# A change to a kernel

A Trainium2 kernel in raw Bass. Each change is traced through the code before it is run; then its result is given, and at the end why.

## The inputs

From the reference program:

~~~python
D_MODEL = 1024
BATCH = 1
SEQ = 512
DEPTH = 1
CHUNK = 64
N_META = 16
Q_BLOCK = 128
EPS = 1e-6
GLA_HEADS = 4
GLA_DK = 64
GLA_DV = 128
GLA_GATE_RANK = 16
GLA_TAU = 16.0
GLA_QK = GLA_HEADS * GLA_DK
GLA_VW = GLA_HEADS * GLA_DV
MLA_HEADS = 4
MLA_Q_RANK = 256
MLA_KV_RANK = 128
MLA_NOPE = 128
MLA_ROPE = 64
MLA_V = 128
MLA_OUT = MLA_HEADS * MLA_V
ROPE_BASE = 10000.0
D_MIX = GLA_VW + MLA_OUT
IN_WIDTHS = (GLA_QK, GLA_QK, GLA_VW, GLA_VW, GLA_GATE_RANK, MLA_Q_RANK, MLA_KV_RANK, MLA_ROPE)
D_IN = sum(IN_WIDTHS)
N_GROUPS = 8
EXPERTS_PER_GROUP = 8
N_EXPERTS = N_GROUPS * EXPERTS_PER_GROUP
TOP_K = 2
D_EXPERT = 512
MOE_BLOCK = 128
HG_HEADS = 8
HG_DK = 64
HG_DV = 64
HG_WIDTH = HG_HEADS * HG_DK
CONV_WIDTH = 512
CONV_K = 3
N_BRANCH = 2
PEER_HEADS = 8
PEER_NKEYS = 128
PEER_N = PEER_NKEYS * PEER_NKEYS
PEER_QDIM = 256
PEER_HALF = PEER_QDIM // 2
PEER_TOPK = 16
PEER_BLOCK = 128
IN_SPLITS = [HG_WIDTH] * 4 + [CONV_WIDTH] * 3 + [N_BRANCH * D_MODEL]
def setup_inputs(seed=0):
    out = dict(first_inputs(seed))
    for name, value in second_inputs(seed + 1).items():
        if name != "x":
            out[name + "_2"] = value
    return out
def setup_inputs(seed=0):
    import zlib
    import numpy as np
    out = dict(_drawn_inputs(seed))
    spreads = {}
    factors = {'mla_q_norm': 4.65,
     'mla_kv_norm': 3.791,
     'router_group_b': 11.61,
     'router_expert_b': 12.656,
     'hg_lb_logits_2': 4.142,
     'hg_out_norm_g_2': 12.171,
     'norm_final_g_2': 23.859,
     'gla_b_a': 3.236,
     'gla_out_norm': 6.238,
     'ffn_norm': 3.574,
     'norm_ffn_g_2': 10.805}
    for name, (base, spread) in spreads.items():
        noise = np.random.default_rng([zlib.crc32(name.encode()), seed]).standard_normal(out[name].shape)
        drawn = base * np.exp(spread * noise) if base else spread * noise
        out[name] = __import__('jax').numpy.asarray(drawn.astype(out[name].dtype))
    for name, factor in factors.items():
        out[name] = (out[name] * factor).astype(out[name].dtype)
    return out
~~~

## The kernel

This version passes the check below. Parts that the changes do not touch are left out, as marked.

~~~python
from contextlib import ExitStack
import numpy as np
import concourse.bass as bass
from concourse import mybir
F32 = mybir.dt.float32
U32 = mybir.dt.uint32
I32 = mybir.dt.int32
ACT = mybir.ActivationFunctionType
ALU = mybir.AluOpType
AX = mybir.AxisListType
P = 128
D = 1024
KD = D // P
SEQ = 512
META = 16
L = META + SEQ
NT = SEQ // P
EPS = 1e-6
CHUNK = 64
MAIN = slice(META, L)
PIECES = (slice(0, META), MAIN)
GLA_H, GLA_DK, GLA_DV, GLA_TAU, GATE_RANK = 4, 64, 128, 16.0, 16
MLA_H, NOPE, ROPE, MLA_V = 4, 128, 64, 128
N_GROUPS, PER_GROUP, D_EXPERT = 8, 8, 512
N_EXPERTS = N_GROUPS * PER_GROUP
KE = D_EXPERT // P
SLOTS = 64
SPILL = (2 * SEQ - 1) // SLOTS
MOE_BLOCKS = N_EXPERTS + SPILL + 1
HG_H, HG_D = 8, 64
# ... lines 31 to 37 stand in the diff
    at = 0
    for name, width in names:
        VEC[name] = slice(at, at + width)
        at += width
    return at
VEC_W = _vec([("mix", KD), ("ffn", KD), ("final", KD), ("mix2", KD), ("ffn2", KD), ("final2", KD),
              ("qn", 2), ("kvn", 1), ("gla_out", GLA_H), ("b_a", 2), ("hg_out", KH),
              ("lb0", KH), ("lb1", KH), ("conv", 3 * KH)])
class Chain:
    def __init__(self, engine, sem):
        self.engine, self.sem, self.n = engine, sem, 0
    def __call__(self, instruction):
        self.n += 1
        instruction.then_inc(self.sem, 1)
        self.engine.wait_ge(self.sem, self.n)
class Core:
    def __init__(self, nc, stack):
        self.nc, self.stack = nc, stack
        self.psum = stack.enter_context(nc.psum_tensor("psum", [P, 8, 512], F32))
        self.sems = []
    def sem(self, name):
        self.sems.append(self.nc.alloc_semaphore(name=name))
        return self.sems[-1]
    def lasting(self, name):
# ... lines 62 to 66 left out
    def sb(self, name, shape, dt=F32):
        return self.stack.enter_context(self.nc.sbuf_tensor("sb_" + name, shape, dt))
    def stage(self, name):
        return Stage(self, name)
class Stage:
    def __init__(self, core, name):
        self.core, self.name = core, name
# ... lines 74 to 78 left out
    def sb(self, name, shape, dt=F32):
        return self.stack.enter_context(self.core.nc.sbuf_tensor(f"{self.name}_{name}", shape, dt))
    def sem(self, name):
        return self.core.sem(f"{self.name}_{name}")
def norm(core, name, src, dst, gain, dim, pieces=(slice(0, SEQ),)):
    nc, ps = core.nc, core.psum
    nk = src.shape[1]
    width = src.shape[2]
    with core.stage(name) as st:
        sq = st.sb("sq", [P, nk, width])
        mean = st.sb("mean", [P, width])
        inv = st.sb("inv", [P, width])
        rs = st.sb("rs", [P, width])
        sq_ready, ss_ready = st.sem("sq"), st.sem("ss")
        inv_ready, rs_ready, own = st.sem("inv"), st.sem("rs"), st.sem("own")
        with nc.Block() as block:
            @block.scalar
            def _(act):
                for k in range(nk):
                    act.activation(sq[:, k], src[:, k], ACT.Square).then_inc(sq_ready, 1)
# ... lines 99 to 109 left out
            def _(dve):
# ... lines 111 to 115 left out
                dve.reciprocal(inv[:], mean[:]).then_inc(inv_ready, 1)
# ... lines 117 to 120 left out
U = 4
class Weights:
    def __init__(self, core):
        self.tiles = core.sb("tiles", [P, U, KD, P])
        self.rows = core.sb("rows", [P, KD, 512])
        self.ready = [core.lasting(f"tiles{u}") for u in range(U)]
        self.summed = [core.lasting(f"summed{u}") for u in range(U)]
        self.rows_ready, self.rows_free = core.lasting("rows"), core.lasting("rows_free")
        self.turns, self.loads = 0, 0
def first_tiles(core, sp, w):
    nk = w.shape[2]
    for u in range(U):
        if core.w.turns:
            sp.wait_ge(core.w.summed[u], core.w.turns)
        sp.dma_start(core.w.tiles[:, u, 0:nk], w[u]).then_inc(core.w.ready[u], 16)
def rows_ahead(core, sp, w):
    if core.w.loads:
        sp.wait_ge(core.w.rows_free, core.w.loads)
    sp.dma_start(core.w.rows[:], w).then_inc(core.w.rows_ready, 16)
    core.w.loads += 1
def project(core, name, w, rhs, n_tiles, pieces, finish, on_vector=False, following=None):
    nc, ps = core.nc, core.psum
    nk = rhs.shape[1]
    turns, done = n_tiles // U, core.w.turns
    wb, w_ready, summed = core.w.tiles, core.w.ready, core.w.summed
    assert n_tiles % U == 0
    core.w.turns += turns
    with core.stage(name) as st:
        out_free = [st.sem(f"free{u}") for u in range(U)]
        with nc.Block() as block:
            @block.sync
            def _(sp):
                with sp.Fori(0, turns - 1) as t:
                    for u in range(U):
                        sp.wait_ge(summed[u], t + (done + 1))
                        sp.dma_start(wb[:, u, 0:nk], w[t * U + (U + u)]).then_inc(w_ready[u], 16)
                if following is not None:
                    first_tiles(core, sp, following)
            @block.tensor
            def _(pe):
                with pe.Fori(0, turns) as t:
                    for u in range(U):
                        pe.wait_ge(w_ready[u], 16 * t + (16 * done + 16))
                        pe.wait_ge(out_free[u], t)
                        for b, c in enumerate(pieces):
                            for k in range(nk):
                                last = nc.tensor.matmul(ps[:, u + 4 * b, 0:c.stop - c.start], wb[:, u, k],
                                                        rhs[:, k, c], start=k == 0, stop=k == nk - 1)
                        last.then_inc(summed[u], 1)
            def empty(engine):
                with engine.Fori(0, turns) as t:
                    for u in range(U):
                        engine.wait_ge(summed[u], t + (done + 1))
                        for b, c in enumerate(pieces):
                            last = finish(engine, t * U + u, ps[:, u + 4 * b, 0:c.stop - c.start], c)
                        last.then_inc(out_free[u], 1)
            if on_vector:
                @block.vector
                def _(dve):
                    empty(dve)
            else:
                @block.scalar
                def _(act):
                    empty(act)
def setup(core, A):
    nc = core.nc
    core.h = core.sb("h", [P, KD, L])
    core.ones = core.sb("ones", [P, P])
    core.ident = core.sb("ident", [P, P])
    core.vec = core.sb("vec", [P, VEC_W])
    loaded = core.sem("setup_loaded")
    with nc.Block() as block:
        @block.sync
        def _(sp):
            sp.dma_start(core.h[:], A["xT"]).then_inc(loaded, 16)
            first_tiles(core, sp, A["w_in"])
            sp.dma_start(core.vec[:], A["vectors"]).then_inc(loaded, 16)
            sp.dma_start(core.ident[:], A["ident"]).then_inc(loaded, 16)
            rows_ahead(core, sp, A["w_v"])
            sp.wait_ge(loaded, 48)
# ... lines 201 to 203 left out
def by_token(core, name, w, xn, out, tiles, extra=None, ahead=None):
    nc, ps = core.nc, core.psum
    nk, width = w.shape[1], w.shape[2]
    wb, loads = core.w.rows, core.w.loads
    with core.stage(name) as st:
        extra_ready, summed = st.sem("w"), st.sem("sum")
# ... lines 210 to 212 left out
        with nc.Block() as block:
# ... lines 214 to 220 left out
            def _(pe):
                pe.wait_ge(core.w.rows_ready, 16 * loads)
                for i, c0, n in tiles:
# ... lines 224 to 226 left out
                    last.then_inc(summed, 1)
                if extra:
# ... lines 229 to 233 left out
                    last.then_inc(summed, 1)
            @block.scalar
            def _(act):
                for j, (i, c0, n) in enumerate(tiles):
                    act.wait_ge(summed, j + 1)
                    last = act.activation(out[0:n, i], ps[0:n, i, 0:width], ACT.Copy)
                last.then_inc(core.w.rows_free, 1)
                if extra:
                    act.wait_ge(summed, len(tiles) + 1)
                    for b, c in enumerate(extra[2]):
                        act.activation(extra[1][:, c], ps[0:m, 6 + b, 0:c.stop - c.start], ACT.Copy)
def gla(core, A, zT, v, a_low, y, consts, loaded, ahead):
    nc, ps, vec, ident = core.nc, core.psum, core.vec, core.ident
    PAIRS, NC = 2, SEQ // CHUNK
    with core.stage("gla") as st:
# ... lines 249 to 255 left out
        gate_ps, lsig, decay = st.sem("gate"), st.sem("lsig"), st.sem("decay")
        acts, dves, logit_ready = st.sem("acts"), st.sem("dves"), st.sem("logit")
        b_ready, e_ready, k_ready = st.sem("b"), st.sem("e"), st.sem("k")
        kt_ps, kt_ready, u_ps, state_ready = st.sem("ktps"), st.sem("kt"), st.sem("u"), st.sem("state")
        s_ps, s_ready, o_ps = st.sem("sps"), st.sem("s"), st.sem("o")
        sq_ready, ss_ps, rs_ready, inv_ready, silu_ready = (
            st.sem(n) for n in ("sq", "ss", "rs", "inv", "silu"))
# ... lines 263 to 265 left out
        with nc.Block() as block:
# ... lines 267 to 270 left out
            def _(pe):
                pe.wait_ge(loaded, 48)
# ... lines 273 to 285 left out
                for p in range(PAIRS):
                    if p:
                        pe.wait_ge(state_ready, p)
                    for j in range(NC):
                        if j == 0:
                            rows, tile = slice(0, META), NT
                        else:
                            rows, tile = slice(CHUNK * ((j - 1) % 2), CHUNK * ((j - 1) % 2) + CHUNK), (j - 1) // 2
# ... lines 294 to 297 left out
                for i in range(NT):
# ... lines 299 to 305 left out
                    last.then_inc(s_ps, 1)
# ... lines 307 to 323 left out
            def _(act):
# ... lines 325 to 332 left out
                act.activation(ed[:], t1[:], ACT.Exp, scale=1.0 / GLA_TAU).then_inc(e_ready, 1)
                act.activation(zT[:, 4:8], zT[:, 4:8], ACT.Silu).then_inc(silu_ready, 1)
                act.wait_ge(k_ready, 1)
                for h in range(GLA_H):
                    act.wait_ge(o_ps, h + 1)
                    act.activation(t1[:, h // 2, 0:SEQ] if h % 2 == 0 else t2[:, h // 2, 0:SEQ],
                                   ps[:, h], ACT.Square).then_inc(sq_ready, 1)
# ... lines 340 to 345 left out
            def _(dve):
                step = Chain(dve, dves)
                dve.wait_ge(gate_ps, 1)
                for p in range(PAIRS):
                    for j, c in enumerate(PIECES):
                        dve.tensor_scalar(kd[:, p, c], ps[:, 2 * p + j, 0:c.stop - c.start],
                                          vec[:, VEC["b_a"]][:, p:p + 1], None, ALU.add).then_inc(logit_ready, 1)
# ... lines 353 to 366 left out
                dve.sem_inc(b_ready, 1)
# ... lines 368 to 372 left out
                dve.sem_inc(k_ready, 1)
# ... lines 374 to 377 left out
                dve.sem_inc(kt_ready, 1)
                for p in range(PAIRS):
                    dve.wait_ge(u_ps, p + 1)
                    step(dve.tensor_copy(state[:, p, 0], update_at(0)))
                    for j in range(1, NC):
                        end = META + j * CHUNK - 1
# ... lines 384 to 394 left out
                for h in range(GLA_H):
                    mean = (b if h % 2 == 0 else ls)[:, h // 2, 0:SEQ]
# ... lines 397 to 407 left out
def mla(core, A, zT, y, consts, loaded):
    nc, ps, vec, ident = core.nc, core.psum, core.vec, core.ident
    SCALE = float(NOPE + ROPE) ** -0.5
    with core.stage("mla") as st:
# ... lines 412 to 420 left out
        q_ps, q_out, k_ps, k_out, v_ps, v_out = (st.sem(n) for n in ("qp", "qo", "kp", "ko", "vp", "vo"))
        r_ps, dves = st.sem("rp"), st.sem("dv")
# ... lines 423 to 480 left out
        stat = st.sb("stat", [P, 4, 16])
        s_ps, s_free, mx, ex, pn, t_ps, t_out, o_ps, o_out, dves2 = (
# ... lines 483 to 487 left out
        with nc.Block() as block:
            @block.tensor
            def _(pe):
                def scores(b):
                    h, i = work[b]
                    if b >= 2:
                        pe.wait_ge(ex, b - 1)
                    r = slice(64 * (h % 2), 64 * (h % 2) + 64)
                    qc = slice(P * i, P * (i + 1))
                    n = P * (i + 1)
                    base = scores_at(b)
                    for o, c in ((base, slice(0, META)), (base + META, slice(META, META + n))):
                        out = flat[:, o:o + c.stop - c.start]
                        nc.tensor.matmul(out, q[:, h, qc], kn[:, h, c], start=True, stop=False)
                        last = nc.tensor.matmul(out, q[r, 4 + h // 2, qc], kr[r, c], start=False, stop=True)
                    last.then_inc(s_ps, 1)
# ... lines 504 to 538 left out
            def _(act):
                def exponentials(b):
                    h, i = work[b]
                    n = META + P * (i + 1)
                    act.wait_ge(mx, b + 1)
                    if b >= 2:
                        act.wait_ge(t_ps, b - 1)
                    act.activation(prob[:, b % 2, 0:n], flat[:, scores_at(b):scores_at(b) + n], ACT.Exp,
                                   bias=stat[:, 1, b:b + 1], scale=SCALE,
                                   accum_out=stat[:, 2, b:b + 1]).then_inc(ex, 1)
# ... lines 549 to 587 left out
def add_projection(core, name, w, y, following=None):
# ... lines 589 to 591 left out
def route(core, A, t, T_rows, slot_tok, slots_u, gates, block_tok, spill):
    nc, ps, ident = core.nc, core.psum, core.ident
    NB = MOE_BLOCKS
    NS = SPILL + 1
    NR = N_GROUPS + N_EXPERTS
    with core.stage("route") as st:
# ... lines 598 to 600 left out
        rows = st.sb("rows", [P, NT, D])
        lg = st.sb("lg", [P, NT, NR])
        g8, gi = st.sb("g8", [P, NT, 8]), st.sb("gi", [P, NT, 8], U32)
        e8, ei = st.sb("e8", [P, NT, 8]), st.sb("ei", [P, NT, 8], U32)
# ... lines 605 to 608 left out
        ea, eo, er = st.sb("ea", [P, NT]), st.sb("eo", [P, NT]), st.sb("er", [P, NT])
        xf = st.sb("xf", [P, 2, NT])
        pick = st.sb("pick", [P, 2, NT, N_EXPERTS])
        both = st.sb("both", [P, NT, N_EXPERTS])
# ... lines 613 to 615 left out
        le, ex = st.sb("le", [P, NS, N_EXPERTS]), st.sb("ex", [P, NS + 1])
        loaded, log_ps, row_ps, row_free, row_out, saved = (st.sem(n) for n in ("ld", "lg", "rp", "rf", "ro", "sv"))
        own, a_in, a_out, pick_ready, rank_ps, slot_ready, zeroed = (
            st.sem(n) for n in ("own", "ai", "ao", "pk", "rk", "sr", "zd"))
# ... lines 620 to 748 left out
def experts(core, A, T_rows, Y_rows, block_tok, spill):
    nc, ps, ident = core.nc, core.psum, core.ident
    F, RING, PAIRS = D_EXPERT, 8, N_EXPERTS // 2
# ... lines 752 to 756 left out
    with core.stage("moe") as st:
        wr = st.sb("w", [P, RING, KD * F])
        idx = st.sb("idx", [S2, 1], U32)
# ... lines 760 to 765 left out
        landed = [st.sem(f"w{n}") for n in range(RING)]
        gathered = [st.sem(f"xg{u}") for u in range(2)]
        stored = [st.sem(f"ys{u}") for u in range(2)]
        used = [st.sem(n) for n in ("gate", "up", "down")]
# ... lines 770 to 891 left out
        with nc.Block() as block:
            @block.sync
            def _(sp):
                def body(b):
                    for half in range(2):
                        e = sp.value_load(spill[0:1, slice_of(b * 2 + half)], min_val=0, max_val=N_EXPERTS - 1)
                        for kind in range(3):
                            sp.wait_ge(used[kind], b + PAIRS)
                            sp.dma_start(wr[:, 2 * kind + half], source[kind][e]).then_inc(landed[2 * kind + half], 16)
                spilled(sp, body)
            @block.gpsimd
            def _(pool):
                def body(b):
                    pool.wait_ge(turned, b + PAIRS)
                    pool.tensor_copy(idx[:], block_tok[:, slice_of(b + PAIRS)]).then_inc(idx_ready, 1)
                    pool.wait_ge(idx_ready, b + 1)
                    pool.sem_inc(gate_pool, 1)
# ... lines 909 to 932 left out
            def _(act):
                def body(b):
# ... lines 935 to 937 left out
                    act.sem_inc(gate_act, 1)
# ... lines 939 to 941 left out
def combine(core, A, Y_flat, slots_u, gates):
    nc, ps, ident = core.nc, core.psum, core.ident
    with core.stage("comb") as st:
        g = st.sb("g", [P, 2, NT, D])
        own = st.sem("own")
        got = [st.sem(f"got{n}") for n in range(2 * NT)]
        mixed, t_ps, t_out = st.sem("mixed"), st.sem("tps"), st.sem("tout")
        with nc.Block() as block:
# ... lines 950 to 962 left out
            def _(dve):
                step = Chain(dve, own)
                for i in range(NT):
# ... lines 966 to 968 left out
                    dve.scalar_tensor_tensor(out=g[:, 0, i], in0=g[:, 0, i], scalar=gates[:, 0, i:i + 1],
                                             in1=g[:, 1, i], op0=ALU.mult, op1=ALU.add).then_inc(mixed, 1)
                for k in range(KD):
                    dve.wait_ge(t_ps, k + 1)
                    dve.tensor_tensor(core.h[:, k, MAIN], core.h[:, k, MAIN], ps[:, k], ALU.add).then_inc(t_out, 1)
            @block.tensor
            def _(pe):
                pe.wait_ge(mixed, NT)
# ... lines 977 to 994 left out
def hgrn(core, A, z, v, y):
    nc, ps, vec, ident = core.nc, core.psum, core.vec, core.ident
    NC = SEQ // CHUNK
    NL = len(LEVELS) + 1
    with core.stage("hg") as st:
# ... lines 1000 to 1005 left out
        F = st.sb("F", [P, 2, KH, SEQ])
        Q, K = st.sb("Q", [P, 2, KH, SEQ]), st.sb("K", [P, 2, KH, SEQ])
# ... lines 1008 to 1012 left out
        (loaded, acts, dves, pools, lb_in, lb_out, sig, forget, logf, b_ready, e_ready, k_ready, q_ready, kt_ps,
         kt_out, u_ps, state_ready, cleared, d_ready, f_ready, ql, kl, s_ps, s_out, o_ps, sq_ready, ss_ps, inv_ready,
         rs_ready, silu_g) = (st.sem(n) for n in (
             "ld", "act", "dve", "pool", "lbi", "lbo", "sig", "fg", "lf", "b", "e", "k", "q", "ktp", "kto", "u",
             "st", "cl", "d", "f", "ql", "kl", "sp", "so", "o", "sq", "ss", "inv", "rs", "sg"))
        with nc.Block() as block:
            @block.sync
            def _(sp):
                for dst, src in ((reset, "reset_main"), (mask[:], "level_masks"), (heads[:], "head_pairs")):
                    sp.dma_start(dst, A[src]).then_inc(loaded, 16)
# ... lines 1023 to 1025 left out
            def _(pool):
# ... lines 1027 to 1032 left out
                pool.sem_inc(cleared, 1)
                for n in range(NL - 1):
                    pool.wait_ge(f_ready, n + 1)
                    if n >= 2:
                        pool.wait_ge(s_ps, NT * (n - 1))
                    pool.tensor_tensor(K[:, n % 2], k, F[:, n % 2], ALU.mult).then_inc(kl, 1)
            @block.scalar
            def _(act):
# ... lines 1041 to 1044 left out
                act.sem_inc(q_ready, 1)
# ... lines 1046 to 1055 left out
                for p in range(KH):
                    act.wait_ge(o_ps, p + 1)
                    act.activation(Q[:, 0, p], ps[:, p], ACT.Square).then_inc(sq_ready, 1)
# ... lines 1059 to 1062 left out
            def _(dve):
# ... lines 1064 to 1068 left out
                dve.sem_inc(lb_in, 1)
# ... lines 1070 to 1077 left out
                dve.sem_inc(forget, 1)
# ... lines 1079 to 1081 left out
                dve.wait_ge(loaded, 48)
# ... lines 1083 to 1089 left out
                dve.sem_inc(b_ready, 1)
                def exponents(n):
# ... lines 1092 to 1099 left out
                    dve.sem_inc(d_ready, 1)
                def queries(n):
                    dve.wait_ge(f_ready, n + 1)
                    if n >= 2:
                        dve.wait_ge(s_ps, NT * (n - 1))
                    step(dve.tensor_tensor(Q[:, n % 2], q, F[:, n % 2], ALU.mult))
                    dve.sem_inc(ql, 1)
# ... lines 1107 to 1111 left out
                dve.sem_inc(k_ready, 1)
# ... lines 1113 to 1128 left out
                dve.sem_inc(state_ready, 1)
                for n in range(NL):
# ... lines 1131 to 1135 left out
                    for i in range(NT):
                        s = n * NT + i
                        dve.wait_ge(s_ps, s + 1)
                        for half in range(2):
                            dve.copy_predicated(att[:, i, half],
                                                mask[:, n:n + 1].to_broadcast([P, KH, P]),
                                                ps[:, 2 * (s % 4) + half].rearrange("p (h c) -> p h c", c=P)
                                                ).then_inc(s_out, 1)
# ... lines 1144 to 1154 left out
            def _(pe):
                pe.wait_ge(loaded, 48)
# ... lines 1157 to 1169 left out
                for n in range(NL):
# ... lines 1171 to 1173 left out
                    for i in range(NT):
                        s = n * NT + i
                        if s >= 4:
                            pe.wait_ge(s_out, 2 * (s - 3))
# ... lines 1178 to 1184 left out
                        last.then_inc(s_ps, 1)
                pe.wait_ge(s_out, 2 * NL * NT)
# ... lines 1187 to 1199 left out
def convolve(core, z, y):
    nc, w = core.nc, core.vec[:, VEC["conv"]]
    with core.stage("conv") as st:
        own = st.sem("own")
        with nc.Block() as block:
# ... lines 1205 to 1208 left out
            def _(dve):
# ... lines 1210 to 1212 left out
                for p in range(KH):
                    step(dve.tensor_scalar(y[:, p], u[:, p], w[:, 2 * KH + p:2 * KH + p + 1], None, ALU.mult))
                    for back in (1, 2):
                        tap = (2 - back) * KH + p
                        step(dve.scalar_tensor_tensor(out=y[:, p, back:], in0=u[:, p, 0:SEQ - back],
                                                      scalar=w[:, tap:tap + 1], in1=y[:, p, back:],
                                                      op0=ALU.mult, op1=ALU.add))
                step(dve.tensor_tensor(y[:], y[:], z[:, 0:KH], ALU.mult))
def second_mixer(core, A):
    with core.stage("mix2") as st:
        xn = st.sb("xn", [P, KD, SEQ])
        ya = st.sb("ya", [P, KH, SEQ])
        seq = (slice(0, SEQ),)
        norm(core, "n3", core.h[:, :, MAIN], core.h[:, :, MAIN], core.vec[:, VEC["final"]], D)
        norm(core, "n4", core.h[:, :, MAIN], xn, core.vec[:, VEC["mix2"]], D)
        with core.stage("mix2a") as s2:
            z, v = s2.sb("z", [P, 3 * KH, SEQ]), s2.sb("v", [P, NT, HG_W])
            project(core, "in2a", A["w_in2a"], xn, 3 * KH, seq,
                    lambda act, m, acc, c: act.activation(z[:, m], acc, ACT.Copy))
            by_token(core, "in2v", A["w_v2"], xn, v, [(i, P * i, P) for i in range(NT)])
            hgrn(core, A, z, v, ya)
        with core.stage("mix2b") as s2:
            z = s2.sb("z", [P, 28, SEQ])
            yb = s2.sb("yb", [P, KH, SEQ])
            project(core, "in2b", A["w_in2b"], xn, 28, seq,
                    lambda act, m, acc, c: act.activation(z[:, m], acc, ACT.Copy), following=A["w_bra"])
            convolve(core, z, yb)
            ga, gb = z[:, 12:20], z[:, 20:28]
            project(core, "bra", A["w_bra"], ya, KD, seq,
                    lambda dve, m, acc, c: dve.tensor_tensor(ga[:, m], ga[:, m], acc, ALU.mult), on_vector=True,
                    following=A["w_brb"])
            project(core, "brb", A["w_brb"], yb, KD, seq,
                    lambda dve, m, acc, c: dve.tensor_tensor(gb[:, m], gb[:, m], acc, ALU.mult), on_vector=True,
                    following=A["w_out2"])
            with core.nc.Block() as block:
                @block.vector
# ... lines 1249 to 1266 stand in the diff
        top, pos = st.sb("top", [P, K]), st.sb("pos", [P, K], U32)
# ... lines 1268 to 1296 stand in the diff
                sp.wait_ge(saved, 16 * NT)
# ... lines 1298 to 1397 stand in the diff
                    step(dve.match_replace(out=spare, in_to_replace=values[:, 0:8], in_values=src, imm_value=LOW))
# ... lines 1399 to 1409 stand in the diff
                    best(top[:], pos[:], cand[:], cand2[:])
                    step(dve.tensor_tensor(ex[:, g % 2], top[:], top[:, 0:1].to_broadcast([P, K]), ALU.subtract))
                    dve.sem_inc(e_in, 1)
                    step(dve.tensor_copy(idf[:], idx[:]))
                    step(dve.tensor_scalar(part[:, 0], pos[:], 4, None, ALU.logical_shift_right))
                    step(dve.tensor_scalar(part[:, 1], pos[:], K - 1, None, ALU.bitwise_and))
                    step(dve.tensor_copy(pf[:], part[:]))
                    for s in range(2):
                        step(dve.tensor_tensor(hit[:], pf[:, s].unsqueeze(2).to_broadcast([P, K, K]),
                                               io[:].unsqueeze(1).to_broadcast([P, K, K]), ALU.is_equal))
                        step(dve.tensor_tensor(hit[:], hit[:], idf[:, s].unsqueeze(1).to_broadcast([P, K, K]), ALU.mult))
                        step(dve.tensor_reduce(found[:, s], hit[:], AX.X, ALU.add))
                    step(dve.scalar_tensor_tensor(out=which[:], in0=found[:, 0], scalar=float(NKEYS), in1=found[:, 1],
                                                  op0=ALU.mult, op1=ALU.add))
                    dve.tensor_copy(pick[:, i, h * K:(h + 1) * K], which[:]).then_inc(picked, 1)
                    dve.wait_ge(e_out, g + 1)
# ... lines 1426 to 1441 stand in the diff
                    step(dve.tensor_scalar(stat[:, i, 1:2], stat[:, i, 0:1], 1.0 / D, EPS, ALU.mult, ALU.add))
                    step(dve.reciprocal(stat[:, i, 2:3], stat[:, i, 1:2]))
# ... lines 1444 to 1477 stand in the diff
        core.w = Weights(core)
        setup(core, A)
        first_mixer(core, A)
        first_ffn(core, A)
        core.recycle()
        second_mixer(core, A)
        core.recycle()
        second_ffn(core, A, out)
def _tiles(w):
    k, m = w.shape
    return w.reshape(k // P, P, m // P, P).transpose(2, 1, 0, 3)
def _rows(w):
    return w.reshape(w.shape[0] // P, P, w.shape[1]).transpose(1, 0, 2)
def _cols(g):
    return g.reshape(-1, P).T
def constants():
    c = {}
    s, t = np.arange(P)[:, None], np.arange(P)[None, :]
    c["ident"] = np.eye(P, dtype=np.float32)
    c["chunk_causal"] = ((s <= t) & (s // CHUNK == t // CHUNK)).astype(np.float32)
    starts = np.ones(L, np.float32)
    starts[0] = 0
    starts[META::CHUNK] = 0
    c["reset"] = np.broadcast_to(starts, (P, L))
# ... lines 1502 to 1521 left out
def lay_out(i):
# ... lines 1523 to 1550 left out
    a["w_query"] = _tiles(i["peer_w_query_2"][0])
    keys = np.stack([i["peer_keys1_2"][0], i["peer_keys2_2"][0]], axis=1)
# ... lines 1553 to 1577 left out
~~~

## The check

Each version is built for the chip and then run in the instruction-level simulator with its race detector on. The run must end, and the outputs must be finite and agree with the reference within bounds. A version can fail by a data race, a semaphore race, a deadlock, NaN or inf, wrong values, a read of memory that it has not written, or a refusal by the build. The simulator fills memory that was never written with NaN and refuses most reads of bytes that still belong to an earlier tile. The race detector takes semaphore waits and drains, with what follows from them, as order. Queue order serves between TensorE's matmuls and transposes, except in the row-tile case below; on another engine it does not order a compute instruction's write after an earlier compute instruction's read, whatever the distance. It also counts as data races, when nothing orders them, two engines on one PSUM bank and 32-partition quadrant, reads included; two matmuls from different row tiles of one tiling mode into one bank and quadrant; and two Pool instructions in which different Q7 cores both read or both write the same 16 partitions, the cores being counted from each operand's start partition. A wait on an engine's compute instruction covers its earlier compute instructions. Most reads of SBUF or PSUM bytes last written under another tensor's name are refused, padding included.

## Change 1, to the kernel above

~~~diff
--- before.py
+++ after.py
@@ -31,7 +31,7 @@
 HG_W = HG_H * HG_D
 KH = HG_W // P
 PEER_H, NKEYS, TOPK = 8, 128, 16
-RING = 14
+RING = 11
 LEVELS = (32, 16, 8, 4, 2, 1)
 VEC = {}
 def _vec(names):
@@ -1249,18 +1249,20 @@
                 def _(dve):
                     dve.tensor_tensor(ga, ga, gb, ALU.add)
             add_projection(core, "out2", A["w_out2"], ga, A["w_query"])
-def peer(core, A, ring, q, hn, out):
+def peer(core, A, hn, out):
     nc, ps, ident = core.nc, core.psum, core.ident
-    HS, H, K = 2 * PEER_H, PEER_H, TOPK
+    H, K = PEER_H, TOPK
     LOW = -3.0e38
-    HEADS, SLOTS_N, BATCH = NT * PEER_H, RING, 4
-    PICKS = H * K
+    PICKS, BATCH, GROUPS, KEPT = H * K, 2, 2 * NT * PEER_H // 2, 4
+    BATCHES, PER = NT * PICKS // BATCH, K // BATCH
+    DIAGS = 4
     with core.stage("peer") as st:
-        keys = ring[:, 7].rearrange("p (n c) -> p n c", c=NKEYS)
+        ring = st.sb("ring", [P, RING, 2 * D])
+        keys = st.sb("keys", [P, 2 * H, NKEYS])
+        q = st.sb("q", [P, 2, SEQ])
+        near, far = st.sb("near", [P, KEPT, 2, 2 * NKEYS]), st.sb("far", [P, H, 2, 2 * NKEYS])
         io = st.sb("iota", [P, K])
-        gain = core.w.tiles[:, 0].rearrange("p k c -> p (k c)")
-        hr = core.w.rows[:].rearrange("p (i b) c -> p i (b c)", b=2)
-        sc, sc2 = st.sb("sc", [P, NT, HS, NKEYS]), st.sb("sc2", [P, 2, NKEYS])
+        sc2 = st.sb("sc2", [P, 2, NKEYS])
         val, idx = st.sb("val", [P, 2, K]), st.sb("idx", [P, 2, K], U32)
         idf = st.sb("idf", [P, 2, K])
         cand, cand2 = st.sb("cand", [P, K * K]), st.sb("cand2", [P, K * K])
@@ -1268,29 +1270,38 @@
         part, pf = st.sb("part", [P, 2, K], U32), st.sb("pf", [P, 2, K])
         hit, found = st.sb("hit", [P, K, K]), st.sb("found", [P, 2, K])
         which = st.sb("which", [P, K])
-        ex, sums = st.sb("ex", [P, 2, K]), st.sb("sums", [P, HEADS, 2])
+        ex, sums = st.sb("ex", [P, 2, K]), st.sb("sums", [P, GROUPS, 2])
         pick = st.sb("pick", [P, NT, PICKS], U32)
-        gate, dots = (st.sb(n, [P, NT, PICKS]) for n in ("gate", "dots"))
-        acts = core.w.tiles[:, 3, 0:NT]
-        mix = core.w.tiles[:, 3, NT:2 * NT]
-        diag = core.w.tiles[:, 1].rearrange("p (u x) c -> p u x c", x=BATCH)
+        gate, dots = st.sb("gate", [P, NT, PICKS]), st.sb("dots", [P, NT, PICKS])
+        acts, mix = st.sb("acts", [P, DIAGS, BATCH]), st.sb("mix", [P, DIAGS, BATCH])
+        diag = st.sb("diag", [P, DIAGS, BATCH, P])
         stat = st.sb("stat", [P, NT, 4])
-        res = core.w.tiles[:, 2].rearrange("p k c -> p (k c)")
-        (loaded, own, s_ps, s_out, r_ps, r_out, picked, e_in, e_out, dotted, gelued, mixed, diagonal, spent, summed, squared,
-         meaned, rooted, done) = (
-            st.sem(n) for n in ("ld", "own", "sp", "so", "rp", "ro", "pick", "ei", "eo", "dot", "gelu", "mix", "diag",
-                                "spent", "sum", "sq", "mean", "root", "done"))
-        landed = [st.sem(f"row{n}") for n in range(SLOTS_N)]
-        saved = st.sem("saved")
-        BATCHES = NT * PICKS // BATCH
+        hr = core.w.rows[:].rearrange("p (i b) c -> p i (b c)", b=2)
+        gain = core.w.tiles[:, 0].rearrange("p k c -> p (k c)")
+        res = core.w.tiles[:, 1].rearrange("p k c -> p (k c)")
+        (loaded, own, q_out, s_ps, s_out, r_ps, r_out, picked, e_in, e_out, dotted, gelued, mixed, diagonal, spent,
+         squared, meaned, rooted, done, saved, gain_in) = (
+            st.sem(n) for n in ("ld", "own", "qo", "sp", "so", "rp", "ro", "pick", "ei", "eo", "dot", "gelu", "mix",
+                                "diag", "spent", "sq", "mean", "root", "done", "saved", "gain"))
+        landed = [st.sem(f"row{n}") for n in range(RING)]
+        w_ready, w_used, turns = core.w.ready, core.w.summed, core.w.turns
+        def tile_of(g):
+            return 2 * (g // (2 * H)) + g % 2
+        def head_of(g):
+            return g % (2 * H) // 2
         def place(b):
-            return b * BATCH // PICKS, b * BATCH % PICKS
+            g = b // PER
+            return tile_of(g), head_of(g) * K + b % PER * BATCH
         with nc.Block() as block:
             @block.sync
             def _(sp):
-                sp.dma_start(keys, A["keys"]).then_inc(loaded, 16)
+                sp.dma_start(keys[:], A["keys"]).then_inc(loaded, 16)
                 sp.dma_start(io[:], A["iota16"]).then_inc(loaded, 16)
-                sp.dma_start(gain, A["final2_rows"]).then_inc(loaded, 16)
+                for m in range(U, 2 * H):
+                    sp.wait_ge(w_used[m % U], turns + m // U)
+                    sp.dma_start(core.w.tiles[:, m % U], A["w_query"][m]).then_inc(w_ready[m % U], 16)
+                sp.wait_ge(w_used[0], turns + 2 * H // U)
+                sp.dma_start(gain, A["final2_rows"]).then_inc(gain_in, 16)
                 for i in range(NT):
                     sp.wait_ge(done, i + 1)
                     sp.dma_start(out[i], res).then_inc(saved, 16)
@@ -1298,100 +1309,161 @@
             @block.gpsimd
             def _(pool):
                 for n in range(NT * PICKS):
-                    i, j, slot = n // PICKS, n % PICKS, n % SLOTS_N
+                    g, slot = n // K, n % RING
+                    i, j = tile_of(g), head_of(g) * K + n % K
                     if n % K == 0:
-                        pool.wait_ge(picked, n // K + 1)
-                    if n == 0:
-                        pool.wait_ge(s_ps, NT)
-                        pool.wait_ge(r_ps, NT)
-                    if n >= SLOTS_N:
-                        pool.wait_ge(spent, n - SLOTS_N + 1)
+                        pool.wait_ge(picked, g + 1)
+                    if n >= RING:
+                        pool.wait_ge(spent, n - RING + 1)
                     pool.indirect_dma_start(out=ring[:, slot], out_offset=None, in_=A["peer_uv"],
                                             in_offset=bass.IndirectOffsetOnAxis(ap=pick[:, i, j:j + 1], axis=0)
                                             ).then_inc(landed[slot], 16)
             @block.tensor
             def _(pe):
-                pe.wait_ge(loaded, 48)
-                for i in range(NT):
-                    if i >= 1:
-                        pe.wait_ge(s_out, i)
-                    for n in range(HS):
-                        last = nc.tensor.matmul(ps[:, n // 4, (n % 4) * P:(n % 4 + 1) * P], q[:, n, i * P:(i + 1) * P],
-                                                keys[:, n], start=True, stop=True)
+                def query(h, s):
+                    m = 2 * h + s
+                    pe.wait_ge(w_ready[m % U], 16 * (turns + m // U + 1))
+                    if h >= 1:
+                        pe.wait_ge(q_out, 2 * (h - 1) + s + 1)
+                    for k in range(KD):
+                        last = nc.tensor.matmul(ps[:, 4 + s], core.w.tiles[:, m % U, k], hn[:, k], start=k == 0, stop=k == KD - 1)
+                    last.then_inc(w_used[m % U], 1)
+                def scores(h):
+                    if h == 0:
+                        pe.wait_ge(loaded, 32)
+                    pe.wait_ge(q_out, 2 * h + 2)
+                    if h >= 1:
+                        pe.wait_ge(s_out, 2 * h)
+                    for s in range(2):
+                        for i in range(NT):
+                            last = nc.tensor.matmul(ps[:, 6 + s, i * P:(i + 1) * P], q[:, s, i * P:(i + 1) * P],
+                                                    keys[:, 2 * h + s], start=True, stop=True)
                     last.then_inc(s_ps, 1)
-                    if i >= 2:
-                        pe.wait_ge(r_out, 2 * i - 2)
+                def rows(i, bank):
                     for k in range(KD):
-                        last = nc.tensor.transpose(ps[:, 4 + 2 * (i % 2) + k // 4, (k % 4) * P:(k % 4 + 1) * P],
+                        last = nc.tensor.transpose(ps[:, bank + k // 4, (k % 4) * P:(k % 4 + 1) * P],
                                                    hn[:, k, i * P:(i + 1) * P], ident[:])
                     last.then_inc(r_ps, 1)
-                pe.wait_ge(s_out, NT)
-                pe.wait_ge(r_out, 2 * NT)
+                def residual(i):
+                    for k in range(KD):
+                        nc.tensor.matmul(ps[:, 2 * i + k // 4, (k % 4) * P:(k % 4 + 1) * P],
+                                         core.h[:, k, META + i * P:META + (i + 1) * P], ident[:],
+                                         start=k % 4 == 0, stop=False, skip_group_check=True)
+                query(0, 0)
+                query(0, 1)
+                rows(0, 0)
+                scores(0)
+                rows(1, 2)
+                query(1, 0)
+                query(1, 1)
+                pe.wait_ge(r_out, 4)
+                residual(0)
+                residual(1)
+                scores(1)
+                query(2, 0)
+                query(2, 1)
+                scores(2)
                 for b in range(BATCHES):
-                    i, j0 = place(b)
-                    bank = 2 * (i % 2)
-                    if j0 == 0:
-                        if i >= 2:
-                            pe.wait_ge(done, i - 1)
-                        for k in range(KD):
-                            nc.tensor.matmul(ps[:, bank + k // 4, (k % 4) * P:(k % 4 + 1) * P],
-                                             core.h[:, k, META + i * P:META + (i + 1) * P], ident[:],
-                                             start=k % 4 == 0, stop=False, skip_group_check=True)
+                    i, j = place(b)
+                    g, at = b // PER, b % PER
+                    if g < 10 and at == 0:
+                        query(3 + g // 2, g % 2)
+                    if g < 10 and g % 2 == 1 and at == PER // 2:
+                        scores(3 + g // 2)
+                    if g == 11 and at == 0:
+                        pe.wait_ge(q_out, 2 * H)
+                        rows(2, 4)
+                    if g == 12 and at == 0:
+                        pe.wait_ge(s_out, 2 * H)
+                        rows(3, 6)
+                    if g in (14, 15) and at == 0:
+                        pe.wait_ge(r_out, 2 * NT)
+                        residual(g - 12)
                     pe.wait_ge(diagonal, BATCH * (b + 1))
                     for x in range(BATCH):
-                        slot = (b * BATCH + x) % SLOTS_N
-                        end = j0 + x == PICKS - 1
+                        slot = (b * BATCH + x) % RING
+                        end = j + x == PICKS - 1
                         for c in range(2):
-                            last = nc.tensor.matmul(ps[:, bank + c], diag[:, b % 2, x], ring[:, slot, D + 512 * c:D + 512 * (c + 1)],
+                            last = nc.tensor.matmul(ps[:, 2 * i + c], diag[:, b % DIAGS, x], ring[:, slot, D + 512 * c:D + 512 * (c + 1)],
                                                     start=False, stop=end, skip_group_check=True)
                         last.then_inc(spent, 1)
             @block.scalar
             def _(act):
-                for i in range(NT):
-                    act.wait_ge(s_ps, i + 1)
-                    act.activation(sc[:, i], ps[:, 0:4].rearrange("p b (n c) -> p (b n) c", c=P), ACT.Copy).then_inc(s_out, 1)
+                def query_out(h, s):
+                    m = 2 * h + s
+                    act.wait_ge(w_used[m % U], turns + m // U + 1)
+                    if h >= 1:
+                        act.wait_ge(s_ps, h)
+                    act.activation(q[:, s], ps[:, 4 + s], ACT.Copy).then_inc(q_out, 1)
+                def scores_out(h):
+                    act.wait_ge(s_ps, h + 1)
+                    if h >= KEPT:
+                        act.wait_ge(picked, 2 * (h - KEPT) + 2)
+                    act.activation(near[:, h % KEPT], ps[:, 6:8, 0:2 * P], ACT.Copy).then_inc(s_out, 1)
+                    act.activation(far[:, h], ps[:, 6:8, 2 * P:4 * P], ACT.Copy).then_inc(s_out, 1)
+                def rows_out(i, bank):
                     act.wait_ge(r_ps, i + 1)
                     for c in range(2):
-                        act.activation(hr[:, i, 512 * c:512 * (c + 1)], ps[:, 4 + 2 * (i % 2) + c], ACT.Copy).then_inc(r_out, 1)
+                        act.activation(hr[:, i, 512 * c:512 * (c + 1)], ps[:, bank + c], ACT.Copy).then_inc(r_out, 1)
                 def exponentials(g):
                     act.wait_ge(e_in, g + 1)
                     act.activation(ex[:, g % 2], ex[:, g % 2], ACT.Exp, accum_out=sums[:, g, 0:1]).then_inc(e_out, 1)
                 def gelu(b):
                     i, j = place(b)
                     act.wait_ge(dotted, BATCH * (b + 1))
-                    act.activation(acts[:, i, j:j + BATCH], dots[:, i, j:j + BATCH], ACT.Gelu).then_inc(gelued, 1)
+                    if b >= DIAGS:
+                        act.wait_ge(mixed, b - DIAGS + 1)
+                    act.activation(acts[:, b % DIAGS], dots[:, i, j:j + BATCH], ACT.Gelu).then_inc(gelued, 1)
                 def diagonals(b):
-                    i, j = place(b)
                     act.wait_ge(mixed, b + 1)
-                    if b >= 2:
-                        act.wait_ge(spent, BATCH * (b - 1))
+                    if b >= DIAGS:
+                        act.wait_ge(spent, BATCH * (b - DIAGS + 1))
                     for x in range(BATCH):
-                        act.activation(diag[:, b % 2, x], ident[:], ACT.Copy, scale=mix[:, i, j + x:j + x + 1]).then_inc(diagonal, 1)
+                        act.activation(diag[:, b % DIAGS, x], ident[:], ACT.Copy, scale=mix[:, b % DIAGS, x:x + 1]).then_inc(diagonal, 1)
                 def squares(i):
-                    act.wait_ge(spent, PICKS * (i + 1))
+                    act.wait_ge(spent, PICKS * (2 * (i // 2) + 2) - (K if i % 2 == 0 else 0))
+                    if i == 0:
+                        act.wait_ge(gain_in, 16)
                     if i >= 1:
                         act.wait_ge(saved, 16 * i)
                     act.activation(res.rearrange("p (b c) -> p b c", b=2),
-                                   ps[:, 2 * (i % 2):2 * (i % 2) + 2], ACT.Square, accum_out=stat[:, i, 0:1]).then_inc(squared, 1)
+                                   ps[:, 2 * i:2 * i + 2], ACT.Square, accum_out=stat[:, i, 0:1]).then_inc(squared, 1)
                     act.wait_ge(meaned, i + 1)
                     act.activation(stat[:, i, 3:4], stat[:, i, 2:3], ACT.Sqrt).then_inc(rooted, 1)
-                per = K // BATCH
-                for g in range(3):
-                    exponentials(g)
+                query_out(0, 0)
+                query_out(0, 1)
+                scores_out(0)
+                rows_out(0, 0)
+                rows_out(1, 2)
+                exponentials(0)
+                query_out(1, 0)
+                query_out(1, 1)
+                exponentials(1)
+                scores_out(1)
+                query_out(2, 0)
+                query_out(2, 1)
+                scores_out(2)
                 for b in range(BATCHES):
+                    g, at = b // PER, b % PER
                     gelu(b)
                     if b >= 1:
                         diagonals(b - 1)
-                    if b % per == per - 1 and b // per + 3 < HEADS:
-                        exponentials(b // per + 3)
-                    if b * BATCH % PICKS == BATCH and b > BATCH:
-                        squares(b * BATCH // PICKS - 1)
+                    if g < 10 and at == 1:
+                        query_out(3 + g // 2, g % 2)
+                    if g < 10 and g % 2 == 1 and at == PER - 2:
+                        scores_out(3 + g // 2)
+                    if g in (11, 12) and at == 1:
+                        rows_out(g - 9, 4 if g == 11 else 6)
+                    if at == PER // 2 and g + 2 < GROUPS:
+                        exponentials(g + 2)
+                    if g in (15, 16, 31) and at == 2:
+                        squares({15: 0, 16: 1, 31: 2}[g])
                 diagonals(BATCHES - 1)
                 squares(NT - 1)
             @block.vector
             def _(dve):
                 step = Chain(dve, own)
-                dve.wait_ge(loaded, 48)
+                dve.wait_ge(loaded, 32)
                 def best(values, places, src, spare):
                     step(dve.max(values[:, 0:8], src))
                     dve.max_index(places[:, 0:8], values[:, 0:8], src)
@@ -1399,11 +1471,11 @@
                     step(dve.max(values[:, 8:16], spare))
                     step(dve.max_index(places[:, 8:16], values[:, 8:16], spare))
                 def retrieve(g):
-                    i, h = g // H, g % H
-                    if h == 0:
-                        dve.wait_ge(s_out, i + 1)
+                    i, h = tile_of(g), head_of(g)
+                    dve.wait_ge(s_out, 2 * h + 2 if i >= 2 else 2 * h + 1)
+                    kept = near[:, h % KEPT] if i < 2 else far[:, h]
                     for s in range(2):
-                        best(val[:, s], idx[:, s], sc[:, i, 2 * h + s], sc2[:, s])
+                        best(val[:, s], idx[:, s], kept[:, s, (i % 2) * P:(i % 2 + 1) * P], sc2[:, s])
                     step(dve.tensor_tensor(cand[:].rearrange("p (a b) -> p a b", b=K),
                                            val[:, 0].unsqueeze(2).to_broadcast([P, K, K]),
                                            val[:, 1].unsqueeze(1).to_broadcast([P, K, K]), ALU.add))
@@ -1426,16 +1498,20 @@
                     step(dve.reciprocal(sums[:, g, 1:2], sums[:, g, 0:1]))
                     step(dve.tensor_scalar(gate[:, i, h * K:(h + 1) * K], ex[:, g % 2], sums[:, g, 1:2], None, ALU.mult))
                 def products(b):
-                    i, j0 = place(b)
+                    i, j = place(b)
+                    if b % PER == 0:
+                        dve.wait_ge(r_out, 2 * i + 2)
                     for x in range(BATCH):
                         n = b * BATCH + x
-                        dve.wait_ge(landed[n % SLOTS_N], 16 * (n // SLOTS_N + 1))
-                        dve.tensor_tensor_reduce(ring[:, n % SLOTS_N, 0:D], ring[:, n % SLOTS_N, 0:D], hr[:, i], 1.0, 0.0, ALU.mult, ALU.add,
-                                                 dots[:, i, j0 + x:j0 + x + 1]).then_inc(dotted, 1)
+                        dve.wait_ge(landed[n % RING], 16 * (n // RING + 1))
+                        dve.tensor_tensor_reduce(ring[:, n % RING, 0:D], ring[:, n % RING, 0:D], hr[:, i], 1.0, 0.0, ALU.mult, ALU.add,
+                                                 dots[:, i, j + x:j + x + 1]).then_inc(dotted, 1)
                 def mixing(b):
                     i, j = place(b)
                     dve.wait_ge(gelued, b + 1)
-                    dve.tensor_tensor(mix[:, i, j:j + BATCH], acts[:, i, j:j + BATCH], gate[:, i, j:j + BATCH],
+                    if b >= DIAGS:
+                        dve.wait_ge(diagonal, BATCH * (b - DIAGS + 1))
+                    dve.tensor_tensor(mix[:, b % DIAGS], acts[:, b % DIAGS], gate[:, i, j:j + BATCH],
                                       ALU.mult).then_inc(mixed, 1)
                 def finish(i):
                     dve.wait_ge(squared, i + 1)
@@ -1444,34 +1520,29 @@
                     dve.sem_inc(meaned, 1)
                     dve.wait_ge(rooted, i + 1)
                     for c in range(2):
-                        last = dve.scalar_tensor_tensor(out=res[:, 512 * c:512 * (c + 1)], in0=ps[:, 2 * (i % 2) + c],
+                        last = dve.scalar_tensor_tensor(out=res[:, 512 * c:512 * (c + 1)], in0=ps[:, 2 * i + c],
                                                         scalar=stat[:, i, 3:4], in1=gain[:, 512 * c:512 * (c + 1)],
                                                         op0=ALU.mult, op1=ALU.mult)
                     step(last)
                     dve.sem_inc(done, 1)
-                per = K // BATCH
-                for g in range(3):
-                    retrieve(g)
-                dve.wait_ge(r_out, 2 * NT)
+                retrieve(0)
+                retrieve(1)
                 for b in range(BATCHES):
+                    g, at = b // PER, b % PER
                     products(b)
                     if b >= 1:
                         mixing(b - 1)
-                    if b % per == per - 1 and b // per + 3 < HEADS:
-                        retrieve(b // per + 3)
-                    if b * BATCH % PICKS == 2 * BATCH and b > 2 * BATCH:
-                        finish(b * BATCH // PICKS - 1)
+                    if at == PER // 2 and g + 2 < GROUPS:
+                        retrieve(g + 2)
+                    if g in (15, 16, 31) and at == 3:
+                        finish({15: 0, 16: 1, 31: 2}[g])
                 mixing(BATCHES - 1)
                 finish(NT - 1)
 def second_ffn(core, A, out):
     with core.stage("ffn2") as st:
-        ring = st.sb("ring", [P, RING, 2 * D])
-        q = ring[:, 8:12].rearrange("p s (a c) -> p (s a) c", c=SEQ)
-        hn = ring[:, 12:14].rearrange("p s (a c) -> p (s a) c", c=SEQ)
+        hn = st.sb("hn", [P, KD, SEQ])
         norm(core, "n5", core.h[:, :, MAIN], hn, core.vec[:, VEC["ffn2"]], D)
-        project(core, "query", A["w_query"], hn, 2 * PEER_H, (slice(0, SEQ),),
-                lambda act, m, acc, c: act.activation(q[:, bass.ds(m, 1)].rearrange("p o c -> p (o c)"), acc, ACT.Copy))
-        peer(core, A, ring, q, hn, out)
+        peer(core, A, hn, out)
 def program(nc, A, out):
     with ExitStack() as stack:
         core = Core(nc, stack)
~~~

### Trace

1. Hunks, in order.
 - `RING` goes 14 to 11.
 - The `peer` signature drops `ring, q`. It allocates its own `ring`, `keys`, `q`, `near`, `far`, `acts`, `mix` and `diag`. `gain` is tiles 0, `res` is tiles 1, `hr` is `rows`. Semaphores `q_out` and `gain_in` are new, and `tile_of`, `head_of`, `place` reorder the work.
 - Sync streams `w_query` tiles 4 to 15, then `gain`.
 - Pool follows the new order.
 - PE computes queries (banks 4, 5), scores (6, 7), row transposes (0-1, 2-3, 4-5, 6-7) and sums in banks 2i, 2i+1.
 - Scalar evacuates the queries, scores and row transposes; Vector reads `near`/`far`, with 4-deep `mix`.
 - `second_ffn` allocates `hn` and drops `project`.

2. Space in bytes per partition. Lasting: h 16896, ones 512, ident 512, vec 81·4 = 324, tiles 16384, rows 16384, in all 51012. `hn` is 16384. In `peer`: ring 11·8192 = 90112, keys 8192, q 4096, near 8192, far 16384, in all 126976. Small ones up to `sums`: 5504. pick, gate and dots 6144; acts and mix 64; diag 4096; stat 64. `peer` is 142848 and the whole is 210244, against about 208 KiB. The old layout was 210180 by the same count, so growth is 64 bytes. It fits, with about 2,600 left. `norm`'s 22 KiB of scratch is released before `peer`.

3. Do the weight counts line up with `project` gone? `first_tiles` in out2 still loads w_query 0..3, leaving `w_ready[u]` at 16·(turns+1). `query` m=0 waits 16·(turns+0+1). Sync m=4 waits `w_used[0] >= turns+1`, given by query m=0; query m=4 waits 16·(turns+2). The middle trip m=9 waits `w_used[1] >= turns+2`, given by m=5. The last, m=15, waits turns+3, given by m=11. `gain` waits turns+4, given by m=12. Each semaphore has one DMA in flight. `res` on tiles 1 is first written in `squares(0)`, after `spent` 240, which comes from PE after query m=13. No reader is left behind.

4. Query and score banks. `query(h, s)` waits `q_out >= 2(h-1)+s+1`, exactly the evacuation of bank 4+s for h-1. `query_out` for h>=1 waits `s_ps >= h`; `s_ps` counts once per head, since the increment stands after both loops. So q is not overwritten under the scores matmuls. `scores(h)` waits `q_out >= 2h+2` and `s_out >= 2h`, so banks 6 and 7 are free. While Scalar reads bank 4, PE may write bank 5, a different bank. No collision is possible here.

5. `near` has four slots. `scores_out(4)` waits `picked >= 2`, and slot 0 was read by groups 0 and 1. `scores_out(7)` waits 8: groups 6 and 7 read slot 3. `retrieve` on tiles 0/1 waits `2*h+1`, the near copy; tiles 2/3 wait `2*h+2`, the far copy. Bank columns `i*P` split at 2P into tiles 0,1 and 2,3, and `(i % 2) * P` picks the right half. For g=17: tile 3, head 0, far[:,0], columns 128:256. Correct.

6. Do transposes and sums share a bank too soon? rows(0) uses banks 0,1 and rows(1) 2,3; `pe.wait_ge(r_out, 4)` precedes residual(0) and (1). rows(2,4) at g=11 waits `q_out` 16, after query(7,1) at g=9. rows(3,6) at g=12 waits `s_out` 16. Residuals 2 and 3 at g=14, 15 wait `r_out` 8. Each residual starts its bank at k=0 or k=4, and later columns find the bits clear and overwrite, as the Trainium skill's PSUM page describes. Later queries and scores never enter banks 0 to 3, so no open sum has its bits cleared.

7. Completion of sums. Tile 0 ends with g=14: 15·16 = 240 picks, and `squares(0)` waits 256-16 = 240. Tile 1 waits 256, tile 2 waits 496, tile 3 waits 512. PE has left those banks by then. `finish` waits `squared`, so Vector and Scalar do not read one bank together. `res` waits `saved` 16·i, and Sync stores after `done`. `gain` is covered for Vector through `gain_in` and then `squared`.

8. Ring of 11. Pool n=11 waits `spent` 1, pick 0; n=511 waits 501, pick 500, the same slot (500%11 = 511%11 = 5). Pool's j is head·16+n%16; `place` gives head·16+(b%8)·2, which agree. The removed `s_ps` and `r_ps` waits guarded the aliasing of q and hn in the ring, which is gone. PE's read of landed rows follows through `dotted`, `gelued`, `mixed`, `diagonal`. One `landed` per slot still holds.

9. Four-deep small buffers. `gelu(b)` waits `mixed >= b-3`, the reader of acts at b-4. `mixing(b)` waits `diagonal >= 2(b-3)`, both reads of mix at b-4. `diagonals(b)` waits `spent >= 2(b-3)`, the matmuls on diag at b-4. For b=4 these are 1, 2 and 2. All exact.

10. Deadlock at the start? Scalar does query_out(0,·), scores_out(0), rows, then exponentials(0), which needs `retrieve(0)`, which needs `s_out` 1: already given. PE runs through query(1,1) and residuals; scores(1) needs `q_out` 4, given between exponentials(0) and (1). exponentials(1) needs only head 0. query_out(2,0) waits `s_ps` 2, available. scores(2) follows with `q_out` 6 and `s_out` 4, both issued by Scalar before scores_out(2).

11. Deadlock in the loop? PE at b=8 issues query(3,1) before its diagonal wait; Scalar drains it at b=9. scores(3) at b=12 needs `q_out` 8 from that; scores_out(3) at b=14 finds `s_ps` 4, since diagonals up to 13 are issued. `retrieve(6)` at b=36 wants `s_out` 7, long given. rows(2) at b=88 is drained at b=89, rows(3) at b=96 at b=97, and `r_out` 8 is ready for b=112. In the b=122 trip squares(0) holds Scalar on `meaned`. Vector needs products(123), whose pick 247 needs `spent` 237, batch 118, whose diagonals are done; mixing(122) needs gelu(122), already issued. In the b=250 trip pick 503 needs 493, batch 246: done. The chain moves.

12. First reads and names. `hr` for tile i is guarded by `r_out >= 2i+2` at each group's first batch. `keys` and `iota` reach PE and Vector through `loaded` 32; `hn` is written by `norm` in an earlier block. New operands are legal: fp32, output of 512 columns per matmul, Scalar reading PSUM and writing SBUF. `HS`, `HEADS` and `SLOTS_N` have no remaining use in the printed lines. `recycle` is left out, but the old project relied on the same lasting counts at the same point.

13. Weighing: no unordered pair, count error or cycle was found. The riskiest new access is residual(2) opening banks 4 and 5, earlier used by queries and rows(2); `pe.wait_ge(r_out, 2 * NT)` closes it. The leftover risk is the roughly 2.5 KiB of space and the hidden lines. The forecast is a pass.

Verdict before the run: it passes the check (chance of passing: 86 in 100).

### Result

The version passed the check.

## Why change 1 passed

A near version failed with a data race:

~~~text
PsumBankConflict: PSUM bank conflict (core 0): Activation READ(psum) and the earlier PE WRITE(psum) both use PSUM bank 4, partitions 0-31, and nothing orders them: the earlier instruction is PE instruction #3521 and engine Activation is only synchronized with PE instructions through #3513.
Prior Instruction I-10149 :  PE Matmult out=[dt.float32@psum_set+2048:[[4096, 128], [1, 512]]] in=[dt.float32@ffn2_hn_set+3584:[[4096, 128], [1, 512]], dt.float32@sb_tiles_set+896:[[4096, 128], [1, 128]]] start_tensor_calc=False stop_tensor_calc=True tile_size=(128, 128) tile_position=(0, 0)  update:S[lasting_summed0]++1
[cut]
~~~

From that version to this one:

~~~diff
--- before.py
+++ after.py
@@ -1280,7 +1280,7 @@
         gain = core.w.tiles[:, 0].rearrange("p k c -> p (k c)")
         res = core.w.tiles[:, 1].rearrange("p k c -> p (k c)")
-        (loaded, own, q_ps, q_out, s_ps, s_out, r_ps, r_out, picked, e_in, e_out, dotted, gelued, mixed, diagonal, spent,
+        (loaded, own, q_out, s_ps, s_out, r_ps, r_out, picked, e_in, e_out, dotted, gelued, mixed, diagonal, spent,
          squared, meaned, rooted, done, saved, gain_in) = (
-            st.sem(n) for n in ("ld", "own", "qp", "qo", "sp", "so", "rp", "ro", "pick", "ei", "eo", "dot", "gelu", "mix",
+            st.sem(n) for n in ("ld", "own", "qo", "sp", "so", "rp", "ro", "pick", "ei", "eo", "dot", "gelu", "mix",
                                 "diag", "spent", "sq", "mean", "root", "done", "saved", "gain"))
         landed = [st.sem(f"row{n}") for n in range(RING)]
@@ -1329,5 +1329,4 @@
                         last = nc.tensor.matmul(ps[:, 4 + s], core.w.tiles[:, m % U, k], hn[:, k], start=k == 0, stop=k == KD - 1)
                     last.then_inc(w_used[m % U], 1)
-                    pe.sem_inc(q_ps, 1)
                 def scores(h):
                     if h == 0:
@@ -1392,5 +1391,6 @@
             def _(act):
                 def query_out(h, s):
-                    act.wait_ge(q_ps, 2 * h + s + 1)
+                    m = 2 * h + s
+                    act.wait_ge(w_used[m % U], turns + m // U + 1)
                     if h >= 1:
                         act.wait_ge(s_ps, h)
@@ -1535,5 +1535,5 @@
                     if at == PER // 2 and g + 2 < GROUPS:
                         retrieve(g + 2)
-                    if g in (15, 16, 31) and at == 4:
+                    if g in (15, 16, 31) and at == 3:
                         finish({15: 0, 16: 1, 31: 2}[g])
                 mixing(BATCHES - 1)
~~~

The place most easily broken is the handoff of a query result from PE to Scalar in bank 4+s. `query` ends with `last.then_inc(w_used[m % U], 1)`, and `query_out` waits `act.wait_ge(w_used[m % U], turns + m // U + 1)`. The increment hangs on the last of the KD = 8 matmuls, so the wait covers them all. For m = 4 the target is `turns` + 2, the value which that query's own last matmul brings.

The near version waited on `q_ps`, raised by a separate `pe.sem_inc(q_ps, 1)`. Its message names PE instruction #3521, which carries `update:S[lasting_summed0]++1`, writes bank 4, and reads tile offset 896 = 7·128, the k = 7 matmul of a query on tile 0. Scalar was synchronized only through #3513, eight instructions short. The Scalar instruction is not named; likely it is the copy in `query_out`.

The deciding rule is on the Trainium skill's PSUM page: a sequencer-only increment can fire once earlier work is dispatched, while the matmul is still in flight; an increment on the producing instruction, or on a drain, signals completion. The message shows the checker applying it. The near version also ran `finish` at `at == 4`; no message concerns that line.

The trace in hindsight. The forecast was right. Step 4 came nearest: it closed reuse of banks 4 to 7 through `q_out` and `s_out`. It never quoted Scalar's wait on `w_used`, the one line that orders the first read of a query result; step 3 counted `w_used` for Sync only. One false phrase, in step 12: "output of 512 columns per matmul". The scores and residual matmuls write 128 columns; queries and row sums write 512. It changes nothing. Step 3's loading of w_query 0..3 rests partly on the left-out body of `add_projection`, and step 2's total on left-out lines that might allocate. The result settles both doubts for build and simulator; a chip run is not run.

To carry over. When a raw kernel moves a PSUM handoff from PE to another engine, check that the awaited semaphore is raised by the last matmul itself, by a later one, by a drain or by an instruction behind a wait or drain that covers that matmul, and not by a separate `sem_inc` with no wait or drain covering that matmul before it. Check this first read as well as the reuse of the bank.
